# A change to a kernel

A Trainium2 kernel in raw Bass for eight cores. Each change is traced through the code before it is run; then its result is given, and at the end why.

## The inputs

From the reference program:

~~~python
D_MODEL = 1024
BATCH = 1
SEQ = 1024
DEPTH = 1
HG_HEADS = 4
HG_DK = 128
HG_DV = 128
HG_W = HG_HEADS * HG_DK
HG_VW = HG_HEADS * HG_DV
HG_CHUNK = 64
SB_HEADS = 8
SB_DH = 64
SB_W = SB_HEADS * SB_DH
DA_HEADS = 4
DA_DH = 64
DA_DV = 2 * DA_DH
DA_QK = DA_HEADS * 2 * DA_DH
DA_W = DA_HEADS * DA_DV
REL_BUCKETS = 32
REL_MAX_DIST = 128
D_FF = 2816
CONV_W = 3
Q_BLOCK = 128
N_BRANCH = 3
RMS_EPS = 1e-6
IN_SPLITS = (HG_W, HG_W, HG_VW, HG_VW,
             SB_W, SB_W, SB_W,
             DA_QK, DA_QK, DA_W,
             N_BRANCH * D_MODEL)
IN_WIDTH = sum(IN_SPLITS)
kernel_name = 'hybrid_hgrn2_stickbreak_diffattn_block'
_drawn_inputs = setup_inputs
def setup_inputs(seed: int = 0) -> dict:
    key = jax.random.key(seed)
    ks = jax.random.split(key, 18)
    def nrm(k, shape, scale):
        return jax.random.normal(k, shape, jnp.float32) * scale
    ff2 = 2 * D_FF
    return {
        'x': nrm(ks[0], (BATCH, SEQ, D_MODEL), 1.0),
        'attn_norm_w': 1.0 + nrm(ks[1], (DEPTH, D_MODEL), 0.05),
        'w_in': nrm(ks[2], (DEPTH, D_MODEL, IN_WIDTH), D_MODEL ** -0.5),
        'hgrn_lower_bounds': nrm(ks[3], (DEPTH, HG_W), 0.5),
        'hgrn_onorm_w': 1.0 + nrm(ks[4], (DEPTH, HG_DV), 0.05),
        'w_hgrn_out': nrm(ks[5], (DEPTH, HG_VW, D_MODEL), HG_VW ** -0.5),
        'w_sb_out': nrm(ks[6], (DEPTH, SB_W, D_MODEL), SB_W ** -0.5),
        'diff_lambda': nrm(ks[7], (DEPTH, 4, DA_DH), 0.1),
        'diff_onorm_w': 1.0 + nrm(ks[8], (DEPTH, DA_DV), 0.05),
        'w_diff_out': nrm(ks[9], (DEPTH, DA_W, D_MODEL), DA_W ** -0.5),
        'rel_bias': nrm(ks[10], (REL_BUCKETS, DA_HEADS), 0.5),
        'w_out': nrm(ks[11], (DEPTH, D_MODEL, D_MODEL), D_MODEL ** -0.5),
        'ffn_norm_w': 1.0 + nrm(ks[12], (DEPTH, D_MODEL), 0.05),
        'w_up': nrm(ks[13], (DEPTH, D_MODEL, ff2), D_MODEL ** -0.5),
        'conv_w': nrm(ks[14], (DEPTH, CONV_W, ff2), CONV_W ** -0.5),
        'conv_b': nrm(ks[15], (DEPTH, ff2), 0.01),
        'w_down': nrm(ks[16], (DEPTH, D_FF, D_MODEL), D_FF ** -0.5),
        'final_norm_w': 1.0 + nrm(ks[17], (D_MODEL,), 0.05),
    }
def setup_inputs(seed=0):
    import zlib
    import numpy as np
    out = dict(_drawn_inputs(seed))
    spreads = {}
    factors = {'hgrn_onorm_w': 3.697, 'conv_b': 8.0, 'diff_onorm_w': 3.813, 'ffn_norm_w': 3.15}
    for name, (base, spread) in spreads.items():
        noise = np.random.default_rng([zlib.crc32(name.encode()), seed]).standard_normal(out[name].shape)
        drawn = base * np.exp(spread * noise) if base else spread * noise
        out[name] = __import__('jax').numpy.asarray(drawn.astype(out[name].dtype))
    for name, factor in factors.items():
        out[name] = (out[name] * factor).astype(out[name].dtype)
    return out
~~~

## The kernel

This version passes the check below. Parts that the changes do not touch are left out, as marked.

~~~python
from contextlib import ExitStack
import math
import numpy as np
import concourse.bass as bass
from concourse import mybir
F32 = mybir.dt.float32
F32R = mybir.dt.float32r
I32 = mybir.dt.int32
ALU = mybir.AluOpType
ACT = mybir.ActivationFunctionType
AX = mybir.AxisListType
CORES = 8
P = 128
S = 1024
D = 1024
KT = D // P
HALF = 512
NT = S // P
HALO = 2
HALO_ROWS = 32
NQ = P + HALO
OWN = slice(HALO, NQ)
HEADS = 4
DH = 64
BT = 512 // P
LEVELS = 7
STEPS = LEVELS + 1
FT = 2816 // P
# ... lines 29 to 33 left out
QK_SCALE = DH ** -0.5
HG_SCALE = P ** -0.5
LAM_INIT = 0.8 - 0.6 * math.exp(0.0)
BUCKETS, MAX_DIST = 32, 128
# ... lines 38 to 47 left out
OWN_FIRST, OWN_BETWEEN = 4, 3
X_SLOT = (0, 1, 2, 3, 4, 2, 3, 0)
NORMS = (2, 3, 0, 4, 1, 5, 6, 7)
PAST = S - P
ASC = S + 1
DESC = 2 * P - 1
ROW = ASC + DESC
ROW_PART = -(-ROW // ROW_GROUPS)
HG, SB, DA = range(3)
LEFT, RIGHT, BOTH = range(3)
W_IN = {"hq": 0, "hf": 4, "hv": 8, "hg": 12, "sq": 16, "sk": 20, "sv": 24, "dq": 28, "dk": 32, "dv": 36, "gate": 40}
SLOTS, LATE_SLOTS = 4, 3
RAW_SLOTS, W_RAW, K_RAW, V_RAW, A_RAW = 9, 8, 8, 2, 4
BANKS = 4
# ... lines 62 to 79 left out
    for kind, args in mlp_sequence():
        units.append(("up", args[0] + FT * args[1]) if kind == "up" else ("down", args[0]))
    return units
UNITS = make_units()
AT = {u: n for n, u in enumerate(UNITS)}
def own_after(q):
    units = [(kind, u) for kind in "QG" for u in range(4)]
    at = q - OWN_FIRST
# ... lines 88 to 100 left out
    add = lambda kind, args, unit, parts=KT: groups.append((kind, args, AT[unit], parts))
    values = lambda b, w: [add("V", (b, half, i), ("in", W_IN[w] + 2 * (half == RIGHT))) for half, i in value_order(b)]
# ... lines 103 to 106 left out
        for kind, u in own_after(q):
# ... lines 108 to 136 left out
GROUPS = make_groups()
GROUP_AT = {(kind, args): g for g, (kind, args, _, _) in enumerate(GROUPS)}
def last_unit(g, part):
    kind, args, unit, parts = GROUPS[g]
# ... lines 141 to 145 left out
    if kind in ("F", "K"):
# ... lines 147 to 150 left out
def used_events():
    at = {AT["down", f]: ("down_ps", f + 1) for f in range(FT)}
# ... lines 153 to 156 left out
USED = used_events()
# ... lines 158 to 164 left out
LATE = SPLIT_OF[AT["down", 0]]
def before(i):
    size, first = (SLOTS, 0) if i < LATE else (LATE_SLOTS, LATE)
    return SPLITS[i - size] if i - size >= first else None
# ... lines 169 to 172 left out
def count_to(by, engine, i):
    return sum(by(m) == engine for m in range(i + 1))
def is_plain(g):
    kind, args = GROUPS[g][:2]
# ... lines 177 to 190 stand in the diff
    waiting, consumed = [], set()
    def parts_of(*names, together=1):
        out = []
        for first in range(0, len(names), together):
            block = names[first:first + together]
            counts = [1 if name[0] == "down" else GROUPS[GROUP_AT[name]][3] for name in block]
            for part, name in [(part, name) for part in range(counts[0]) for name in block]:
# ... lines 198 to 201 left out
                unit, count = (AT["down", name[1][0]], 1) if down else (GROUPS[g][2], last_unit(g, part))
# ... lines 203 to 205 left out
                at = state["split"]
                if state["part"] - state["hi"] >= HI_GAP and at < len(SPLITS):
                    if state["used"] > (AT["branch", DA, KT // 2 - 1] if before(at) is None else before(at)):
                        steps.append(("hi", at))
                        waiting.append((state["part"] + (LO_LAG if at >= LATE else 0), at))
# ... lines 211 to 218 left out
    def run(parts, between=()):
        between = list(between)
        for n, steps in enumerate(parts):
            while between and between[0][0] <= n:
                order.append(between.pop(0)[1])
            order.extend(steps)
        order.extend(step for _, step in between)
    def wide(steps):
        return [(at if at <= 16 else 16 + (at - 16) // 2 if at <= 112 else at - 48, step) for at, step in steps]
    values = lambda b: parts_of(*[("V", (b, half, i)) for half, i in value_order(b)])
# ... lines 229 to 231 left out
    for q in range(CHUNKS):
# ... lines 233 to 236 left out
        at = lambda n, *steps: [(n, step) for step in steps]
# ... lines 238 to 278 left out
    run(values(SB), wide(
        [(3, ("hg_state", 2)), (20, ("hg_halo", 2)), (20, ("hg_turn", 3))] + levels[:1]
        + levels[1:2] + [(30, ("hg_state", 3))] + levels[2:4] + [(41, ("hg_halo", 3))] + levels[4:]))
    order.append(("sb_setup",))
# ... lines 283 to 290 stand in the diff
    da = [(4, ("da_bias",)), (5, ("da_halo", 0)), (4, ("da_halo_exp",)), (9, ("da_logits", 0, 0)), (3, ("da_halo_norm",)),
          (6, ("da_logits", 0, 1)), (4, ("da_exp", 0)), (6, ("da_halo", 1)), (10, ("da_comb", 0)), (21, ("da_turn", 0))]
# ... lines 293 to 296 left out
    da += [(6, ("da_pv", HEADS - 1)), (6, ("fin", DA, 0)), (8, ("fin_mm", DA)), (6, ("fin", DA, 1))]
# ... lines 298 to 307 left out
    run(parts_of(*[("out", (d,)) for d in range(BANKS, KT)]))
    order.append(("norm2",))
    sequence = mlp_sequence()
    run(parts_of(*sequence[:BANKS], together=2))
    mlp = parts_of(*sequence[BANKS:])
    run(mlp, [(len(mlp) - at, ("up_tail", 2 * FT + n)) for n, at in enumerate((3,))])
    order.append(("norm3",))
    assert not waiting
    return order
# ... lines 317 to 329 stand in the diff
def make_places():
    step_at = {}
    for at, step in enumerate(ORDER):
        step_at[step] = at
    group_end = {}
    for g, (_, _, unit, parts) in enumerate(GROUPS):
# ... lines 336 to 343 left out
    for count, at in ((RAW_SLOTS, lambda i: 0),
                      (W_RAW, lambda i: group_end[SPLITS[LATE - SLOTS + i // 2]]),
                      (K_RAW, lambda i: step_at["da_logits", HEADS - 1, 1]),
                      (V_RAW, lambda i: step_at["da_pv", HEADS - 1]),
                      (A_RAW, lambda i: step_at["evac", GROUP_AT["y", (DA, KT - 1)]])):
# ... lines 349 to 351 left out
    places, issue, last = [], [], 0
    for n in range(len(UNITS)):
        at, slot = min(free)
        free.remove((at, slot))
        last = max(last, at, step_at["norm", 2] if n == SLOTS else step_at["norm", 0] if n == SLOTS + OWN_BETWEEN else 0)
# ... lines 357 to 362 left out
    eng.matmul(out, a_hi, b_hi, start=start, stop=False, skip_group_check=True)
    eng.matmul(out, a_hi, b_lo, start=False, stop=False, skip_group_check=True)
    return eng.matmul(out, a_lo, b_hi, start=False, stop=stop, skip_group_check=True)
def f32(ap):
    return ap.bitcast(F32)
def at_least(eng, sem, value):
    if value > 0:
        eng.wait_ge(sem, value)
# ... lines 371 to 376 left out
v_hi values_out q_hi zeroed
sg_ok abs_ok exp_ok lnf_ok logf_ok tiny_ok scan_ok arg_ok hg_x vrow_ps vrow_ok turned newest_ok
# ... lines 379 to 385 stand in the diff
c0_ok c1_ok silu_ok a_ok a_hi a_lo down_ps sq3_ok mean3_ok ln3_ok r3_ok yw3_ok y3_dve y3_act stored
"""
def program(nc, dram, out):
    with ExitStack() as outer:
# ... lines 390 to 392 left out
        bias_rows = nc.dram_tensor("bias_rows", [HEADS, ROW], F32).ap()
        def sb(ctx, name, shape, dt=F32):
            return ctx.enter_context(nc.sbuf_tensor(name, shape, dt))
        stay = outer
        with ExitStack() as early:
            W = sb(early, "W", [P, SLOTS, 2, KT, P], F32R)
# ... lines 399 to 419 left out
        region_a, region_b = ExitStack(), ExitStack()
# ... lines 421 to 431 left out
        with ExitStack() as hg:
# ... lines 433 to 438 left out
            sg, later = oT[HG], oT[SB][:].rearrange("p h q -> p (h q)")
            q4 = later[:, 0:HEADS * P].rearrange("p (h t) -> p h t", h=HEADS)
            q_halo = later[:, HEADS * P:HEADS * NQ].rearrange("p (h t) -> p h t", h=HEADS)
# ... lines 442 to 444 left out
            levels = sb(hg, "hg_levels", [P, STEPS, P], I32)
            by_head = lambda ap: ap.rearrange("p (h t) -> p h t", h=HEADS)
# ... lines 447 to 463 stand in the diff
        region_a.close()
        da_q = sb(region_a, "da_q", [P, HEADS, 2, NQ], F32R)
        hq = sb(region_a, "da_hq", [P, HEADS, HALO_ROWS])
        bias = sb(region_a, "da_bias", [P, 2, S])
        bias_h = sb(region_a, "da_bias_h", [P, S])
        lg = sb(region_a, "da_lg", [P, 2, S])
        lgh = sb(region_a, "da_lgh", [P, S])
        wT = sb(region_a, "da_wT", [P, NT, NQ])
        wf = sb(region_a, "da_wf", [P, NT, 8])
# ... lines 473 to 504 left out
        ps = [outer.enter_context(nc.psum_tensor(f"ps{i}", [P, 2 * HALF], F32)) for i in range(4)]
        bank = lambda b: ps[b // 2][:, (b % 2) * HALF:(b % 2 + 1) * HALF]
        T0, T1 = ps[2], ps[3]
# ... lines 508 to 510 left out
        g_of = lambda kind, *args: GROUP_AT[kind, args]
        root_at = lambda q: 2 + q if q < RAW_CHUNKS else q % 2
        past_k = g_of("K", DA, 3, 1) + 1
        lead = lambda ap: ap.rearrange("p h q -> p (h q)")
        halves = lambda ap, l: ap.rearrange("p (b two t) -> p b two t", two=2, t=P >> (l + 1))
        xslot = lambda l: (hge[:, 0:HALF], hge[:, HALF:S], logf[:, 0:HALF])[l % 3]
        kq = logf[:, HALF:S]
# ... lines 518 to 533 stand in the diff
            eng.wait_ge(s["zc_dve" if masked else "zc_act"], count)
        def raw_of(n):
            slot = PLACES[n]
            for tiles, count in ((raw, RAW_SLOTS), (raw_w, W_RAW), (raw_k, K_RAW), (raw_v, V_RAW), (raw_a, A_RAW)):
                if slot < count:
                    return tiles[:, slot]
                slot -= count
        def x_of(q):
            return xr[X_SLOT[q]][:]
        def x_loaded(eng, q):
            eng.wait_ge(x_in[X_SLOT[q]], 16 if q < X_SLOTS else 32)
        def raw_loaded(eng, n):
            eng.wait_ge(raw_in[n % IN_FLIGHT], 16 * (n // IN_FLIGHT + 1))
        def split_wait(eng, i):
            engine = lo_by(i)
            eng.wait_ge(s[f"lo_{engine}"], count_to(lo_by, engine, i))
        def out_wait(eng, g):
            count = sum(is_plain(n) == is_plain(g) for n in range(g + 1))
            eng.wait_ge(s["values_out" if is_plain(g) else "evacuated"], count)
        def used_wait(eng, n):
            signal, count = USED[n]
# ... lines 555 to 569 left out
        def _(sp):
# ... lines 571 to 616 left out
            for at, step in enumerate(ORDER):
# ... lines 618 to 631 left out
                elif kind == "da_load":
                    sp.wait_ge(s["done"], past_k)
                    src = bias_rows[0, ASC:ASC + P]
                    src = bass.AP(src.tensor, src.offset, [[1, P], [ROW, HEADS], [1, P]])
# ... lines 636 to 640 left out
                    for r in range(4):
                        src = bias_rows[0, r % 2:r % 2 + PAST]
                        src = bass.AP(src.tensor, src.offset, [[ROW, HEADS], [1, PAST]])
# ... lines 644 to 662 left out
        def _(pool):
            pool.memset(ones[:], 1.0).then_inc(s["ones_ok"], 1)
            def copy(out_ap, in_ap):
                return pool.tensor_scalar(out_ap, in_ap, 1.0, 0.0, ALU.mult, ALU.add)
            def split_hi(n):
                if hi_by(n) == "pool":
                    make_hi(pool, n)
                    copy(ring(n, 0), raw_of(SPLITS[n])).then_inc(s["hi_pool"], 1)
            def split_lo(n):
                if lo_by(n) == "pool":
# ... lines 673 to 678 stand in the diff
                copy(bias[:, u % 2, 0:P], own_bias[:, u]).then_inc(s["pad_ok"], 1)
            for step in ORDER:
                kind, args = step[0], step[1:]
                if kind == "hi":
                    split_hi(args[0])
                elif kind == "lo":
                    split_lo(args[0])
                elif kind == "hg_gate":
# ... lines 687 to 691 left out
                    out_wait(pool, g_of("V", HG, RIGHT, 0))
                    copy(v_own[:], v_plain[:, 0, 0]).then_inc(s["zeroed"], 1)
                elif kind == "hg_diag":
                    pool.wait_ge(s["arg_ok"], HEADS)
                    pool.memset(suffix[:, 0:HALF], 0.0).then_inc(s["zeroed"], 1)
                elif kind == "sb_setup":
# ... lines 698 to 717 stand in the diff
                    pool.memset(bias_h[:, P:S], 0.0).then_inc(s["zeroed"], 1)
                    pool.memset(bias_h[:, 0:P], CAUSAL)
                elif kind == "da_bias":
                    pool.wait_ge(s["halo_in"], 16 * 5)
                    pool.tensor_tensor(bias_h[:, P:S], bias_h[:, P:S], pad[:, P:S], ALU.add).then_inc(s["pad_ok"], 1)
# ... lines 723 to 725 left out
                elif kind == "da_turn":
# ... lines 727 to 729 left out
                    at_least(pool, s["da_pv"], u)
                    copy(wT[:, :, 0:HALO], wf[:, :, u::HEADS]).then_inc(s["halo_put"], 1)
# ... lines 732 to 734 left out
        def _(act):
            act.preload_act_table_set(EXP_LN)
            def split_hi(n):
# ... lines 738 to 743 stand in the diff
                if kind == "V":
                    b, half, i = args
                    act.wait_ge(s["done"], g + 1)
                    if b == SB and (half, i) in ((LEFT, 0), (BOTH, 2)):
                        act.wait_ge(s["state_ps"], 2 if half == LEFT else HEADS)
                    if b == DA and i == 0:
                        act.wait_ge(s["pv_ok"], 2 * NB if half == LEFT else SB_STEPS)
                    cols = value_cols(half)
                    ps_g = ps_g[:, 0:cols.stop - cols.start]
                    if b == SB and i == 0 and half == LEFT:
                        act.wait_ge(s["zeroed"], 2)
                    if b == HG and i < RAW_CHUNKS:
                        act.wait_ge(s["col_ok"], i + 1)
                        act.activation(v_plain[:, i, 0, cols], ps_g, ACT.Identity, scale=column[:, i:i + 1]).then_inc(s["values_out"], 1)
                    elif b != SB:
                        act.activation(v_plain[:, i, 0, cols], ps_g, ACT.Copy).then_inc(s["values_out"], 1)
                    else:
                        act.activation(v[:, i, 0, cols], ps_g, ACT.Copy).then_inc(s["v_hi"], 1)
                elif kind == "K":
                    b, u, h = args
                    act.wait_ge(s["done"], g + 1)
                    cols = slice(HALF * h, HALF * (h + 1))
# ... lines 766 to 772 stand in the diff
                elif kind == "F":
                    u, h = args
                    n = 2 * u + h
                    cols = slice(HALF * h, HALF * (h + 1))
                    act.wait_ge(s["done"], g + 1)
                    at_least(act, s["turned"], u)
                    act.activation(hge[:, cols], ps_g, ACT.Abs).then_inc(s["abs_ok"], 1)
                    act.wait_ge(s["abs_ok"], n + 1)
                    act.activation(hge[:, cols], hge[:, cols], ACT.Exp, scale=-1.0).then_inc(s["exp_ok"], 1)
                    act.wait_ge(s["exp_ok"], n + 1)
                    act.activation(hge[:, cols], hge[:, cols], ACT.Ln, bias=1.0).then_inc(s["lnf_ok"], 1)
                    if h == 1:
                        out_wait(act, g)
                        act.activation(f128[:, u:u + 1], logf[:, P:P + 1], ACT.Exp).then_inc(s["tiny_ok"], 1)
                        act.activation(k128[:, u:u + 1], hge[:, P:P + 1], ACT.Exp, scale=-1.0).then_inc(s["tiny_ok"], 1)
                        act.wait_ge(s["arg_ok"], u + 1)
                        act.activation(key4[:, u], hge[:, 0:P], ACT.Exp)
                        act.activation(hge[:, P:S], hge[:, P:S], ACT.Exp).then_inc(s["hg_x"], 1)
                elif kind == "Q" and args[0] == DA:
# ... lines 792 to 795 left out
                    for h in range(2):
                        rows = slice(DH * h, DH * (h + 1))
                        act.activation(hq[rows, u, HALO * h:HALO * (h + 1)], ps_g[rows, 0:HALO], ACT.Copy,
                                       scale=QK_SCALE).then_inc(s["q_hi"], 1)
# ... lines 800 to 805 left out
            def up(n):
                if n < 2 * FT:
# ... lines 808 to 812 left out
                    act.activation(c[:, f % C_SLOTS, i], bank(g % BANKS)[:, OWN], ACT.Identity, bias=taps[:, 3:4],
                                   scale=taps[:, 2:3]).then_inc(s["c0_ok"], 1)
# ... lines 815 to 819 left out
                if not odd and 0 <= f < FT:
                    act.wait_ge(s["a_ok"], f + 1)
                    act.activation(a_hl[:, f, 0], c[:, f % C_SLOTS, 0], ACT.Copy).then_inc(s["a_hi"], 1)
            def finish(b, part):
                n = 1 if b == HG else 2
                o, sq_b, r = fin_tiles(b)
                if part == 0 and b == HG:
                    act.wait_ge(s["inter_ps"], 1)
                    act.wait_ge(s["step_ps"], STEPS)
                    act.activation(o[:, :, OWN], by_head(bank(6)), ACT.Copy).then_inc(s["o_ok"], 1)
                    act.activation(o[:, :, 0:HALO], bank(7)[:, 2 * P:2 * P + 8].rearrange("p (h t) -> p h t", t=2),
                                   ACT.Copy).then_inc(s["o_ok"], 1)
# ... lines 832 to 840 left out
                for i in range(2):
                    act.activation(r[:, 2 * i:2 * i + 2], bank(4 + i)[:, 0:2 * NQ].rearrange("p (h q) -> p h q", h=2), ACT.Ln,
# ... lines 843 to 870 stand in the diff
                    act.wait_ge(s["pv_ok"], i + 1)
                    for h in range(2):
                        rows, cols = slice(DH * h, DH * (h + 1)), slice(NQ * h, NQ * (h + 1))
                        act.activation(oT[SB][rows, u], bank(7)[rows, cols], ACT.Copy).then_inc(s["so_hi"], 1)
            for step in ORDER:
                kind, args = step[0], step[1:]
                if kind == "hi":
# ... lines 878 to 1007 left out
        def _(dve):
# ... lines 1009 to 1127 left out
            def keep(n):
# ... lines 1129 to 1133 left out
                mask = LEVELS if n == 0 else n - 1
                dve.copy_predicated(score, levels[:, mask:mask + 1].to_broadcast([P, HEADS, P]),
                                    by_head(bank(4 + n % 2))).then_inc(s["keep_ok"], 1)
            def exponent(l):
# ... lines 1138 to 1145 left out
                dve.tensor_tensor(blocks(xslot(l)), cum, cum[:, :, h - 1:h].to_broadcast([P, HALF // (2 * h), 2 * h]),
                                  ALU.subtract).then_inc(s["lev_d"], 1)
# ... lines 1148 to 1150 left out
                dve.tensor_tensor(d[:, :, 1], d[:, :, 1], halves(flat(q4), l)[:, :, 1], ALU.mult).then_inc(s["lev_x"], 1)
            def finish(b, part):
# ... lines 1153 to 1161 left out
                if b == HG:
                    dve.wait_ge(s["sg_ok"], 1)
                    dve.tensor_tensor(r, r, sg[:], ALU.mult).then_inc(s["fin_rg"], 1)
                    dve.wait_ge(s["fin_rg"], 1)
# ... lines 1166 to 1200 stand in the diff
            def negate_max(u):
                dve.wait_ge(s["lg_ok"], 1 + 4 * u + 4)
                dve.tensor_tensor(mx, half_mx[:, 0], half_mx[:, 1], ALU.max).then_inc(s["mx_ok"], 1)
                dve.wait_ge(s["mx_ok"], u + 1)
                dve.tensor_scalar(nm, mx, -1.0, None, ALU.mult).then_inc(s["nm_ok"], 1)
            def difference(u):
# ... lines 1207 to 1210 left out
                dve.tensor_tensor(rl, rs[:, 1:2], neg_lam, ALU.mult).then_inc(s["comb_ok"], 1)
                dve.tensor_scalar(lg[:, 0], lg[:, 0], rs[:, 0:1], None, ALU.mult).then_inc(s["comb_ok"], 1)
# ... lines 1213 to 1351 left out
        def _(pe):
# ... lines 1353 to 1362 left out
            def part_of(g, part):
# ... lines 1364 to 1378 left out
                elif kind == "V":
# ... lines 1380 to 1382 left out
                    rows = key_rows(i) if b == SB else slice(P * i, P * (i + 1))
                    slot = SPLIT_OF[n] % SLOTS
                    tiles = 4 if half == BOTH else 2
                    w_hi, w_lo = (W[:, slot:slot + tiles, w, part] for w in range(2))
# ... lines 1387 to 1414 left out
            def down(f):
                n, last = AT["down", f], f == FT - 1
# ... lines 1417 to 1419 left out
                for half in range(2):
                    cols = slice(HALF * half, HALF * (half + 1))
                    w_hi, w_lo = (flat(ring(n, part))[:, cols] for part in range(2))
                    mm = product(pe, T1[:, cols], a_hl[:, f, 0], a_hl[:, f, 1], w_hi, w_lo, False, last)
                    if half == 1 or last:
                        mm.then_inc(s["down_ps"], 1)
            def split_wait_all(n):
# ... lines 1427 to 1470 stand in the diff
                    pe.wait_ge(s["w_lo"], i + 1)
                    if b == 0:
# ... lines 1473 to 1479 stand in the diff
            for step in ORDER:
                kind, args = step[0], step[1:]
# ... lines 1482 to 1485 left out
                elif kind == "column":
# ... lines 1487 to 1489 left out
                    for i in range(partials(q)):
                        mm = pe.matmul(bank(6 + q)[:, 0:1], sq[:, q, i], ones[:, 0:1], start=i == 0, stop=i == partials(q) - 1,
                                       skip_group_check=True)
# ... lines 1493 to 1501 left out
                elif kind == "rows":
                    pe.wait_ge(s["rows_in"], 64)
                    pe.wait_ge(s["ln_ok"], CHUNKS)
                    for i in range(ROW_GROUPS):
                        rows, count = slice(BUCKETS * i, BUCKETS * (i + 1)), min(ROW - ROW_PART * i, ROW_PART)
# ... lines 1507 to 1595 left out
                elif kind == "da_halo":
                    pe.wait_ge(s["comb_ok"], 4)
                    pe.wait_ge(s["bias_own"], 1)
                    for i in range(NT):
                        mm = pe.matmul(bank(7)[:, 8 * i:8 * (i + 1)], lgh[:, P * i:P * (i + 1)], pick, start=True, stop=True,
                                       skip_group_check=True)
                    mm.then_inc(s["halo_turned"], 1)
                elif kind == "da_logits":
# ... lines 1604 to 1606 left out
                    for q_part, k_part in ((0, 0), (0, 1), (1, 0)):
                        for i in range(2):
                            rows = slice(DH * i, DH * (i + 1))
# ... lines 1610 to 1621 left out
                elif kind == "da_pv":
# ... lines 1623 to 1627 left out
                    if u == 0:
                        out_wait(pe, g_of("V", DA, RIGHT, NT - 1))
                    for j in range(NT):
                        mm = pe.matmul(bank(6)[:, 0:NQ], v_plain[:, j, 0, cols], wT[:, j], start=j == 0, stop=j == NT - 1,
                                       skip_group_check=True)
                    mm.then_inc(s["da_pv"], 1)
                elif kind == "norm2":
# ... lines 1635 to 1639 left out
                    for d in range(KT):
                        pe.matmul(T1[:, P * d:P * (d + 1)], x2[:, d, OWN], ident[:], start=P * d % HALF == 0, stop=False,
                                  skip_group_check=True)
def host_constants():
    i = np.arange(P)
# ... lines 1645 to 1658 stand in the diff
    scaled = np.log(np.maximum(n, 1).astype(np.float32) / exact) / math.log(MAX_DIST / exact)
    large = np.minimum(exact + (scaled * (BUCKETS - exact)).astype(np.int32), BUCKETS - 1)
    bucket = np.where(n < exact, n, large)
    hot = (np.arange(BUCKETS)[:, None] == bucket[None, :]).astype(np.float32)
    row_mask = np.ascontiguousarray(np.broadcast_to(np.where(dist < 0, CAUSAL, 0).astype(np.float32), (HEADS, ROW)))
    level = np.zeros((P, STEPS, P), np.int32)
    for l in range(LEVELS):
        h = P >> (l + 1)
        level[:, l] = (key // (2 * h) == query // (2 * h)) & (key % (2 * h) < h) & (query % (2 * h) >= h)
# ... lines 1668 to 1680 left out
def kernel(**inputs):
# ... lines 1682 to 1689 left out
    weights = np.stack([tiles["branch", u[1]][u[2]] if u[0] == "branch" else tiles[u[0]][u[1]] for u in UNITS])
# ... lines 1691 to 1705 left out
        first = P * core
        earlier = x[:first][::-1]
        rows = np.concatenate([x[first:first + P], earlier, np.zeros((PAST - first, D), x.dtype)])
        own = np.concatenate([rows[P:P + HALO][::-1], rows[:P]])
# ... lines 1710 to 1720 left out
    own = [r.results[core]["out0"] for core in range(CORES)]
    return np.ascontiguousarray(np.concatenate(own))[None]
~~~

## The check

Each version is built for the chip and then run in the instruction-level simulator with its race detector on. The run must end, and the outputs must be finite and agree with the reference within bounds. A version can fail by a data race, a semaphore race, a deadlock, NaN or inf, wrong values, a read of memory that it has not written, or a refusal by the build. The simulator fills memory that was never written with NaN and refuses most reads of bytes that still belong to an earlier tile.

## Change 1, to the kernel above

~~~diff
--- before.py
+++ after.py
@@ -177,14 +177,9 @@
     return (kind == "V" and args[0] != SB) or (kind == "K" and args[0] == SB)
 HI_GROUPS = [g for g, group in enumerate(GROUPS) if group[0] in "VK" and not is_plain(g)]
 def key_rows(j):
-    if j in (0, NT - 1):
-        return slice(P * j, P * (j + 1))
-    first = P + 2 * P * ((j - 1) // 2) + (j - 1) % 2
-    return slice(first, first + 2 * P - 1, 2)
-def tiles_in(k):
-    return len(SB_BLOCKS[k % NB])
-def paired(k):
-    return sum(tiles_in(n) == 2 for n in range(k + 1))
+    return slice(P) if j == 0 else slice(P + j - 1, S, PAST_TILES)
+def chained(k):
+    return sum(n % NB > 0 for n in range(k + 1))
 def make_order():
     order = []
     state = {"split": 0, "used": 0, "part": 0, "hi": 0}
@@ -283,8 +278,8 @@
     run(parts_of(("Q", (SB, 0)), ("K", (SB, 0, 0)), ("K", (SB, 0, 1))))
     for u in range(1, 4):
         run(parts_of(("K", (SB, u, 0)), ("Q", (SB, u)), ("K", (SB, u, 1))),
-            [(at, ("sb", NB * (u - 1) + b)) for b, at in enumerate((2, 6, 11, 17, 21))])
-    run(values(DA), [(at, ("sb", NB * 3 + b)) for b, at in enumerate((5, 14, 23, 31, 39, 46, 52, 58, 64, 70))])
+            [(at, ("sb", NB * (u - 1) + b)) for b, at in enumerate((3, 9, 15, 20))])
+    run(values(DA), [(at, ("sb", NB * 3 + b)) for b, at in enumerate((4, 13, 22, 31, 38, 44, 50, 55, 60, 65))])
     run(parts_of(*[("K", (DA, u, h)) for u in range(4) for h in range(2)]))
     order.append(("da_load",))
     run(parts_of(*[("Q", (DA, u)) for u in range(4)]))
@@ -317,13 +312,14 @@
 HI_GAP = 3
 DA_FIRST, DA_REST = 24, 24
 LO_LAG = 8
-SB_BLOCKS = ((0,), (1, 2), (3, 4), (5, 6), (7,))
-NB = len(SB_BLOCKS)
+NB = NT // 2
 SB_STEPS = HEADS * NB
+PAST_TILES = NT - 1
 MASKED = 2
-TRI, REST, W_EXP, W_LO, PV = 2, 3, 3, 4, 5
+OWN_TRI, OWN_ARG, OWN_REST = 1, 2, 3
+NEAR, W_LAG, PV = 1, 5, 6
 SIG_TILES = ((0, 2 * KT), (2 * KT, 3 * KT))
-NZ, NE, NS, NW = 5, 2, 3, 3
+NZ, NE, NW = 6, 2, 3
 C_SLOTS = 4
 SILU_LAG, A_LAG, A_HI_LAG, A_LO_LAG = 1, 1, 2, 2
 ORDER = make_order()
@@ -379,7 +375,7 @@
 xT_ok state_ps s129_ok s128_ok halo_ps kq_ok step_ps lev_d lev_e lev_x keep_ok
 qe_e qe_ok inter_ps intra_ps o_ok
 fin_sq fin_ss fin_ln fin_r fin_rg fin_o
-mask_ok z_ok zc_dve zc_act cap_ok e_ok l_ok sp_ok both_ok near_ok sp_hi sp_lo tri_ok rest_ok sarg_ok w_ok w_hi w_lo pv_ok so_hi
+mask_ok z_ok zc_dve zc_act cap_ok e_ok l_ok sp_ok half_ok sum_ok near_ok sp_hi sp_lo own_ps own_arg rest_ok past_ps f_ok x_ok w_ok w_hi w_lo pv_ok so_hi
 row_ps row_ok rows_out lam_step flip_ps bias_own pad_ok lg_ps lg_ok mx_ok nm_ok p_ok comb_ok w_ready
 halo_turned halo_copied halo_put da_turned wT_act wT_dve da_pv da_o
 sig_ok m_sum sq2_ok ss2_ok ln2_ok r2_ok h2_ok
@@ -447,17 +443,18 @@
             score = by_head(suffix[:, 0:HALF])
             hg_o = by_head(hge[:, 0:HEADS * NQ])
         q_sb = sb(region_b, "sb_q", [P, 2, NQ])
-        masks = sb(region_b, "sb_masks", [P, 5, P], F32R)
-        negmask = sb(region_b, "sb_negmask", [P, 3, NQ])
+        masks = sb(region_b, "sb_masks", [P, 3, P], F32R)
+        negmask = sb(region_b, "sb_negmask", [P, 2 * MASKED, NQ])
         with ExitStack() as scratch:
             k_sb = sb(scratch, "k_sb", [P, 2, S])
             zc = sb(scratch, "sb_zc", [P, NZ, 2, 2 * NQ])
             e = sb(scratch, "sb_e", [P, NE, 2, 2 * NQ])
-            sp_hl = sb(scratch, "sb_sp", [P, NS, 2, 2 * NQ], F32R)
+            sp_hl = sb(scratch, "sb_sp", [P, 2, 2, 2 * NQ], F32R)
+            far = sb(scratch, "sb_far", [P, 2 * NQ])
             w_hl = sb(scratch, "sb_w", [P, NW, 2, 2, 2 * NQ], F32R)
         with ExitStack() as scratch:
             sb(scratch, "below_masks", [P, 2 * S])
-            mask_raw = sb(scratch, "sb_mask_raw", [P, 5, P])
+            mask_raw = sb(scratch, "sb_mask_raw", [P, 3, P])
         k01 = sb(region_b, "k01", [P, 2, 2, S], F32R)
         k23 = sb(region_b, "k23", [P, 2, 2, S], F32R)
         region_b.close()
@@ -518,16 +515,10 @@
         flat = lambda ap: ap.rearrange("p c t -> p (c t)")
         def ring(i, part):
             return W[:, i % SLOTS, part] if i < LATE else W_late[:, (i - LATE) % LATE_SLOTS, part]
-        def last_use(eng, k):
-            if k % NB < NB - 1:
-                eng.wait_ge(s["rest_ok"], sum(n % NB < NB - 1 for n in range(k + 1)))
-            else:
-                eng.wait_ge(s["tri_ok"], k + 1)
-        def of_tiles(ap, k):
-            return ap[:, 0:tiles_in(k)]
-        def logits(k):
-            n = tiles_in(k)
-            return T0.rearrange("p (h n) -> p h n", h=2)[:, :, 0:n * NQ].rearrange("p h (t q) -> p t h q", t=n)
+        def logits():
+            return T0.rearrange("p (h n) -> p h n", h=2)[:, :, 0:2 * NQ].rearrange("p h (t q) -> p t h q", t=2)
+        def later_tiles(ap, k):
+            return ap[:, 1:2] if k % NB == 0 else ap
         def logits_wait(eng, k):
             masked = k % NB < MASKED
             count = sum((n % NB < MASKED) == masked for n in range(k + 1))
@@ -673,6 +664,10 @@
                     hi_wait(pool, n)
                     pool.tensor_tensor(ring(n, 1), raw_of(SPLITS[n]), f32(ring(n, 0)),
                                        ALU.subtract).then_inc(s["lo_pool"], 1)
+            def split_sums(at, sums, count):
+                copy(sp_hl[:, at, 0], sums).then_inc(s["sp_hi"], 1)
+                pool.wait_ge(s["sp_hi"], count)
+                pool.tensor_tensor(sp_hl[:, at, 1], sums, f32(sp_hl[:, at, 0]), ALU.subtract).then_inc(s["sp_lo"], 1)
             def head_bias(u):
                 pool.wait_ge(s["head_in%d" % (u % 2)], 16 * (u // 2 + 1))
                 pool.tensor_tensor(bias[:, u % 2, P:S], bias[:, u % 2, P:S], pad[:, P:S], ALU.add)
@@ -698,20 +693,22 @@
                     pool.wait_ge(s["fin_o"], 1)
                     pool.wait_ge(s["sb_const_in"], 32)
                     copy(masks[:], mask_raw[:]).then_inc(s["mask_ok"], 1)
-                elif kind == "sb":
+                elif kind == "sb" and args[0] < SB_STEPS:
                     k = args[0]
-                    if k < SB_STEPS:
-                        pool.wait_ge(s["sp_ok"], k + 1)
-                        total = e[:, k % NE, tiles_in(k) - 1]
-                        if tiles_in(k) == 2:
-                            pool.tensor_tensor(total, total, e[:, k % NE, 0], ALU.add).then_inc(s["both_ok"], 1)
-                            pool.wait_ge(s["both_ok"], paired(k))
-                        if k >= NS:
-                            last_use(pool, k - NS)
-                        copy(sp_hl[:, k % NS, 0], total).then_inc(s["sp_hi"], 1)
-                        pool.wait_ge(s["sp_hi"], k + 1)
-                        pool.tensor_tensor(sp_hl[:, k % NS, 1], total, f32(sp_hl[:, k % NS, 0]),
-                                           ALU.subtract).then_inc(s["sp_lo"], 1)
+                    u, b = divmod(k, NB)
+                    e_k, e_before = e[:, k % NE], e[:, (k - 1) % NE]
+                    pool.wait_ge(s["sp_ok"], k + 1)
+                    if b == 0:
+                        at_least(pool, s["rest_ok"], u)
+                        split_sums(0, e_k[:, 0], 2 * u + 1)
+                    else:
+                        pool.tensor_tensor(e_k[:, 0], e_k[:, 0], e_before[:, 1], ALU.add).then_inc(s["half_ok"], 1)
+                        pool.wait_ge(s["half_ok"], chained(k))
+                        pool.tensor_tensor(e_k[:, 1], e_k[:, 1], e_k[:, 0], ALU.add).then_inc(s["sum_ok"], 1)
+                    if b == NB - 1:
+                        pool.wait_ge(s["sum_ok"], chained(k))
+                        at_least(pool, s["past_ps"], u)
+                        split_sums(1, e_k[:, 1], 2 * u + 2)
                 elif kind == "da_load":
                     pool.wait_ge(s["done"], past_k)
                     pool.memset(hq[:], 0.0)
@@ -738,6 +735,26 @@
                 if hi_by(n) == "act":
                     make_hi(act, n)
                     act.activation(ring(n, 0), raw_of(SPLITS[n]), ACT.Copy).then_inc(s["hi_act"], 1)
+            def keys_out(u, h, ps_g):
+                past = k_sb[:, u % 2, P:S].rearrange("p (j n) -> p n j", j=PAST_TILES)
+                if h == 0:
+                    act.activation(k_sb[:, u % 2, 0:P], ps_g[:, 0:P], ACT.Copy)
+                first = 0 if h == 0 else HALF - P
+                last = first + (HALF - P if h == 0 else HALF)
+                at = first
+                while at < last:
+                    n, j = divmod(at, PAST_TILES)
+                    whole = (last - at) // PAST_TILES if j == 0 else 0
+                    src = ps_g[:, at + P - HALF * h:]
+                    if whole:
+                        out = act.activation(past[:, n:n + whole], src[:, 0:whole * PAST_TILES].rearrange("p (n j) -> p n j", j=PAST_TILES),
+                                             ACT.Copy)
+                        at += whole * PAST_TILES
+                    else:
+                        count = min(PAST_TILES - j, last - at)
+                        out = act.activation(past[:, n, j:j + count], src[:, 0:count], ACT.Copy)
+                        at += count
+                return out
             def evacuate(g):
                 kind, args = GROUPS[g][:2]
                 ps_g = bank(g % BANKS)
@@ -766,7 +783,7 @@
                     if b == SB:
                         act.wait_ge(s["fin_o"], 1)
                         at_least(act, s["z_ok"], NB * (u - 1))
-                        act.activation(k_sb[:, u % 2, cols], ps_g, ACT.Copy).then_inc(s["values_out"], 1)
+                        keys_out(u, h, ps_g).then_inc(s["values_out"], 1)
                     else:
                         act.wait_ge(s["pv_ok"], SB_STEPS)
                         act.activation(keys(u)[:, 0, cols], ps_g, ACT.Copy).then_inc(s["v_hi"], 1)
@@ -843,28 +860,36 @@
                                    bias=eps, scale=1.0 / P).then_inc(s["fin_ln"], 1)
                 act.wait_ge(s["fin_ln"], 2 * n)
                 act.activation(r, r, ACT.Exp, scale=-0.5).then_inc(s["fin_r"], 1)
+            def weights(n):
+                act.wait_ge(s["near_ok"], n + 1)
+                if n % NB == 0:
+                    act.wait_ge(s["own_arg"], n // NB + 1)
+                act.activation(zc[:, n % NZ], zc[:, n % NZ], ACT.Exp).then_inc(s["x_ok"], 1)
             def stick(k):
+                if k % NB == OWN_ARG and k < SB_STEPS:
+                    weights(k - OWN_ARG)
+                if 0 <= k - NEAR < SB_STEPS and (k - NEAR) % NB:
+                    weights(k - NEAR)
                 if k < SB_STEPS and k % NB >= MASKED:
                     act.wait_ge(s["z_ok"], k + 1)
                     at_least(act, s["w_lo"], k - NZ + 1)
-                    out = of_tiles(zc[:, k % NZ], k).rearrange("p t (h q) -> p t h q", h=2)
-                    act.activation(out, logits(k), ACT.Copy).then_inc(s["zc_act"], 1)
-                i = k - W_EXP
-                if 0 <= i < SB_STEPS:
-                    act.wait_ge(s["sarg_ok"], i + 1)
-                    w = of_tiles(zc[:, i % NZ], i)
-                    act.activation(w, w, ACT.Exp).then_inc(s["w_ok"], 1)
-                if k < SB_STEPS:
-                    act.wait_ge(s["cap_ok"], k + 1)
-                    e_k = of_tiles(e[:, k % NE], k)
-                    act.activation(e_k, e_k, ACT.Exp).then_inc(s["e_ok"], 1)
-                    act.wait_ge(s["e_ok"], k + 1)
-                    act.activation(e_k, e_k, ACT.Ln, bias=1.0).then_inc(s["l_ok"], 1)
-                i = k - W_EXP
+                    out = zc[:, k % NZ].rearrange("p t (h q) -> p t h q", h=2)
+                    act.activation(out, logits(), ACT.Copy).then_inc(s["zc_act"], 1)
+                i = k - W_LAG
                 if 0 <= i < SB_STEPS:
                     act.wait_ge(s["w_ok"], i + 1)
                     at_least(act, s["pv_ok"], i - NW + 1)
-                    act.activation(of_tiles(w_hl[:, i % NW, 0], i), w, ACT.Copy).then_inc(s["w_hi"], 1)
+                    act.activation(w_hl[:, i % NW, 0], zc[:, i % NZ], ACT.Copy).then_inc(s["w_hi"], 1)
+                if k < SB_STEPS:
+                    act.wait_ge(s["cap_ok"], k + 1)
+                    act.activation(e[:, k % NE], e[:, k % NE], ACT.Exp).then_inc(s["e_ok"], 1)
+                    act.wait_ge(s["e_ok"], k + 1)
+                    act.activation(e[:, k % NE], e[:, k % NE], ACT.Ln, bias=1.0).then_inc(s["l_ok"], 1)
+                if k % NB == 0 and 0 < k <= SB_STEPS:
+                    u = k // NB - 1
+                    act.wait_ge(s["past_ps"], u + 1)
+                    at_least(act, s["w_ok"], NB * u)
+                    act.activation(far[:], bank(6)[:, 0:2 * NQ], ACT.Exp, scale=-1.0).then_inc(s["f_ok"], 1)
                 i = k - PV
                 if i >= 0 and i % NB == NB - 1:
                     u = i // NB
@@ -1166,35 +1191,42 @@
                 onorm = hg_onorm if b == HG else da_onorm
                 dve.scalar_tensor_tensor(out=oT[b][:], in0=o, scalar=onorm, in1=r, op0=ALU.mult, op1=ALU.mult).then_inc(s["fin_o"], 1)
             def stick(k):
+                u, b = divmod(k, NB)
+                i = k - W_LAG
+                if 0 <= i < SB_STEPS:
+                    dve.wait_ge(s["x_ok"], i + 1)
+                    dve.wait_ge(s["f_ok"], i // NB + 1)
+                    w = later_tiles(zc[:, i % NZ], i)
+                    others = far[:].rearrange("p (o n) -> p o n", o=1).to_broadcast([P, 1 if i % NB == 0 else 2, 2 * NQ])
+                    dve.tensor_tensor(w, w, others, ALU.mult).then_inc(s["w_ok"], 1)
+                if b == OWN_ARG and k < SB_STEPS:
+                    own = zc[:, (k - OWN_ARG) % NZ, 0]
+                    dve.wait_ge(s["own_ps"], u + 1)
+                    dve.tensor_tensor(own, own, bank(6)[:, 0:2 * NQ], ALU.subtract).then_inc(s["own_arg"], 1)
                 if k < SB_STEPS:
-                    z, e_k = of_tiles(zc[:, k % NZ], k), of_tiles(e[:, k % NE], k)
-                    if k % NB < MASKED:
+                    z, e_k, n = zc[:, k % NZ], e[:, k % NE], k - NE
+                    if b < MASKED:
                         dve.wait_ge(s["z_ok"], k + 1)
                         dve.wait_ge(s["sb_const_in"], 32)
                         at_least(dve, s["w_lo"], k - NZ + 1)
-                        n = tiles_in(k)
-                        mask = negmask[:, k % NB:k % NB + n].rearrange("p t (o q) -> p t o q", o=1).to_broadcast([P, n, 2, NQ])
-                        dve.tensor_tensor(z.rearrange("p t (h q) -> p t h q", h=2), logits(k), mask, ALU.add).then_inc(s["zc_dve"], 1)
+                        mask = negmask[:, 2 * b:2 * b + 2].rearrange("p t (o q) -> p t o q", o=1).to_broadcast([P, 2, 2, NQ])
+                        dve.tensor_tensor(z.rearrange("p t (h q) -> p t h q", h=2), logits(), mask, ALU.add).then_inc(s["zc_dve"], 1)
                     logits_wait(dve, k)
-                    at_least(dve, s["sp_lo"], k - NE + 1)
-                    at_least(dve, s["near_ok"], paired(k - NE))
+                    if n >= 0:
+                        dve.wait_ge(s["near_ok"], n + 1)
+                        at_least(dve, s["sum_ok"], chained(n + 1))
+                        dve.wait_ge(s["sp_lo"], 2 * (n // NB) + (2 if n % NB == NB - 1 else 1))
                     dve.tensor_scalar(e_k, z, EXP_CAP, None, ALU.min).then_inc(s["cap_ok"], 1)
-                i = k - TRI + 1
-                if 0 <= i < SB_STEPS and tiles_in(i) == 2:
-                    dve.wait_ge(s["both_ok"], paired(i))
-                    dve.tensor_tensor(zc[:, i % NZ], zc[:, i % NZ], e[:, i % NE], ALU.subtract).then_inc(s["near_ok"], 1)
-                i = k - TRI
+                i = k - NEAR
                 if 0 <= i < SB_STEPS:
-                    dve.wait_ge(s["tri_ok"], i + 1)
-                    at_least(dve, s["near_ok"], paired(i))
-                    z_i = of_tiles(zc[:, i % NZ], i)
-                    later = bank(6)[:, 0:2 * NQ].rearrange("p (o n) -> p o n", o=1).to_broadcast([P, tiles_in(i), 2 * NQ])
-                    dve.tensor_tensor(z_i, z_i, later, ALU.subtract).then_inc(s["sarg_ok"], 1)
-                i = k - W_LO
+                    dve.wait_ge(s["sp_ok"], i + 1)
+                    at_least(dve, s["sum_ok"], chained(i))
+                    z_i, e_i = later_tiles(zc[:, i % NZ], i), later_tiles(e[:, i % NE], i)
+                    dve.tensor_tensor(z_i, z_i, e_i, ALU.subtract).then_inc(s["near_ok"], 1)
+                i = k - W_LAG
                 if 0 <= i < SB_STEPS:
                     dve.wait_ge(s["w_hi"], i + 1)
-                    hi, lo = (of_tiles(w_hl[:, i % NW, part], i) for part in range(2))
-                    dve.tensor_tensor(lo, of_tiles(zc[:, i % NZ], i), f32(hi), ALU.subtract).then_inc(s["w_lo"], 1)
+                    dve.tensor_tensor(w_hl[:, i % NW, 1], zc[:, i % NZ], f32(w_hl[:, i % NW, 0]), ALU.subtract).then_inc(s["w_lo"], 1)
                 if k < SB_STEPS:
                     dve.wait_ge(s["l_ok"], k + 1)
                     dve.tensor_tensor(e_k, e_k, z, ALU.max).then_inc(s["sp_ok"], 1)
@@ -1427,44 +1459,41 @@
                 for k in ({n, n - 1} if n else {n}):
                     split_wait(pe, k)
             def stick(k):
+                u, b = divmod(k, NB)
+                later = bank(6)[:, 0:2 * NQ]
+                def sums(mask, at, start, stop):
+                    for part in range(2):
+                        mm = pe.matmul(later, masks[:, mask], sp_hl[:, at, part], start=start and part == 0, stop=stop and part == 1,
+                                       skip_group_check=True)
+                    return mm
                 if k < SB_STEPS:
-                    u, b = divmod(k, NB)
                     if b == 0:
                         out_wait(pe, g_of("Q", SB, u))
-                        out_wait(pe, g_of("K", SB, u, 0))
-                    if b == NB // 2:
                         out_wait(pe, g_of("K", SB, u, 1))
                     if k == 0:
                         pe.wait_ge(s["fin_ln"], 2)
                         pe.wait_ge(s["mask_ok"], 1)
                     else:
                         logits_wait(pe, k - 1)
-                    for n, j in enumerate(SB_BLOCKS[b]):
+                    for n in range(2):
+                        j = 2 * b + n
                         for h in range(2):
                             rows = slice(DH * h, DH * (h + 1))
-                            mm = pe.matmul(bank(4 + h)[:, NQ * n:NQ * (n + 1)], k_sb[rows, u % 2, key_rows(j)], q_sb[rows, u % 2],
+                            mm = pe.matmul(bank(4 + h)[:, NQ * n:NQ * (n + 1)], k_sb[rows, u % 2, P * j:P * (j + 1)], q_sb[rows, u % 2],
                                            start=True, stop=True, skip_group_check=True)
                     mm.then_inc(s["z_ok"], 1)
-                later = bank(6)[:, 0:2 * NQ]
-                i = k - REST
-                if 0 <= i < SB_STEPS and i % NB < NB - 1:
-                    pe.wait_ge(s["sarg_ok"], i + 1)
-                    for part in range(2):
-                        mm = pe.matmul(later, masks[:, 1 if i % NB == 0 else 3], sp_hl[:, i % NS, part], start=False, stop=False,
-                                       skip_group_check=True)
-                    mm.then_inc(s["rest_ok"], 1)
-                i = k - TRI
-                if 0 <= i < SB_STEPS:
-                    b = i % NB
-                    pe.wait_ge(s["sp_lo"], i + 1)
-                    if i == 0:
+                if b == 0 and 0 < k <= SB_STEPS:
+                    pe.wait_ge(s["sp_lo"], 2 * u)
+                    sums(2, 1, False, True).then_inc(s["past_ps"], 1)
+                if b == OWN_TRI and k < SB_STEPS:
+                    pe.wait_ge(s["sp_lo"], 2 * u + 1)
+                    if u == 0:
                         pe.wait_ge(s["o_ok"], 3)
-                    if b == 0:
-                        at_least(pe, s["sarg_ok"], i)
-                    for part in range(2):
-                        mm = pe.matmul(later, masks[:, (0, 2, 2, 2, 4)[b]], sp_hl[:, i % NS, part], start=b == 0 and part == 0,
-                                       stop=b == NB - 1 and part == 1, skip_group_check=True)
-                    mm.then_inc(s["tri_ok"], 1)
+                    at_least(pe, s["f_ok"], u)
+                    sums(0, 0, True, False).then_inc(s["own_ps"], 1)
+                if b == OWN_REST and k < SB_STEPS:
+                    pe.wait_ge(s["own_arg"], u + 1)
+                    sums(1, 0, False, False).then_inc(s["rest_ok"], 1)
                 i = k - PV
                 if i >= 0:
                     u, b = divmod(i, NB)
@@ -1473,7 +1502,8 @@
                         at_least(pe, s["so_hi"], 2 * u)
                         out_wait(pe, g_of("V", SB, *((BOTH, NT - 1) if u < 2 else (RIGHT, 1))))
                     cols = slice(P * u, P * (u + 1))
-                    for n, j in enumerate(SB_BLOCKS[b]):
+                    for n in range(2):
+                        j = 2 * b + n
                         mm = product(pe, bank(7)[:, 0:2 * NQ], v[:, j, 0, cols], v[:, j, 1, cols], w_hl[:, i % NW, 0, n],
                                      w_hl[:, i % NW, 1, n], j == 0, j == NT - 1)
                     mm.then_inc(s["pv_ok"], 1)
@@ -1645,14 +1675,13 @@
     key, query = i[:, None], i[None, :]
     eye = np.eye(P, dtype=np.float32)
     own = (key >= query).astype(np.float32)
-    past = (key <= query).astype(np.float32)
     strict = (key < query).astype(np.float32)
-    neg = np.zeros((P, 3, NQ), np.float32)
+    neg = np.zeros((P, 2 * MASKED, NQ), np.float32)
     neg[:, 0, 0:HALO] = NEG
     neg[:, 0, HALO:] = np.where(key >= query, NEG, 0)
     neg[0, 1, 0:HALO] = NEG
     neg[0, 2, 0] = NEG
-    sb = np.stack([own, 1 - own, strict, 1 - strict, past], axis=1).astype(np.float32)
+    sb = np.stack([own, 1 - own, strict], axis=1).astype(np.float32)
     dist = np.concatenate([np.arange(-1, S), np.arange(P - 1, -P, -1)])
     n = np.maximum(dist, 0)
     exact = BUCKETS // 2
~~~

### Trace

1. The diff, hunk by hunk.
 - `key_rows`: stride-7 past tiles; `tiles_in`/`paired` become `chained`.
 - `make_order`: positions of the `("sb", n)` steps, four per head (NB = 4), ten in the last run.
 - Constants: NB 5→4, SB_STEPS 16, NEAR 1, W_LAG 5, PV 6, OWN_TRI/OWN_ARG/OWN_REST 1/2/3, NZ 5→6; NS removed.
 - Semaphore names: adds half_ok, sum_ok, own_ps, own_arg, past_ps, f_ok, x_ok; drops both_ok, tri_ok, sarg_ok.
 - Tiles: masks 5→3, negmask 3→4, zc six slots, sp_hl two, new `far`.
 - `last_use`, `of_tiles` removed; `logits()` now always two tiles; `later_tiles` added.
 - Pool: `split_sums` and a running sum within each partition over e.
 - ACT: `keys_out` writes permuted k_sb; `weights`; `stick` reordered.
 - DVE `stick`: own_arg, near, multiplication by `far`.
 - PE `stick`: bank 6 sums, plain tile columns of k_sb.
 - Host: four negmask tiles, three masks.

2. Key layout. `slice(P + j - 1, S, PAST_TILES)` puts past key 7n+j-1 on partition n of tile j, with 896/7 = 128 rows. In `keys_out` with h=0, past indices 0..383 are copied: 54 whole groups (378), then `count = min(7, 6)` = 6. With h=1, first=384 gives n=54, j=6, count 1, and 385 = 55·7 leaves 73 whole groups, ending at 896. The source offset is 384+128-512 = 0. Both sides agree with tile columns `P * j:P * (j + 1)`. No gap remains unwritten.

3. Is the arithmetic the same function? Own tile: `own` is key >= query, so bank 6 holds the inclusive sum. `1 - own` then completes the own total, and `strict` adds earlier partitions of the past. `far` is exp of minus that, and past weights are exp(z - inclusive chain)·far. Masked halo keys: past key 0 is tile 1 partition 0 (`neg[0, 1, 0:HALO]`), and past key 1 is tile 2 partition 0 (`neg[0, 2, 0]`). Steps 0 and 1 use mask tiles 0..1 and 2..3. Values hold.

4. Space. A zc slot is 2·260·4 = 2080 B: +2080. sp_hl loses 2080, far adds 1040, negmask +520, masks -1024. Net growth is about half a KiB at most. The total cannot be formed from printed lines.

5. Pool chain. Can `e_before[:, 1]` be read before its sum lands? Step k+1 waits `sp_ok` ≥ k+2. DVE raises that after its near for i=k, which waits `sum_ok` for `chained(k)`. So the sum is complete, and the completion goes through a semaphore. Within a step, `half_ok` orders the second add. Slot reuse at k waits near_ok n+1, sum_ok chained(n+1) and sp_lo for n = k-2, which covers all readers. The two sp_hl slots are guarded by `rest_ok` ≥ u and `past_ps` ≥ u.

6. Bank 6. Own sum at b=1 (own_ps), DVE read (own_arg), rest at b=3 after `own_arg`, past at the next head's b=0, ACT read (f_ok), and the following start waits `at_least(pe, s["f_ok"], u)`. PE writes and the DVE/ACT reads alternate through completion semaphores. No collision, and no second group uses this bank meanwhile.

7. Order of x_ok. Per head, ACT calls weights(4u) then weights(4u+1) at step 4u+2, weights(4u+2) at 4u+3, weights(4u+3) at 4u+4. The count follows n, so DVE's `x_ok` ≥ i+1 means what it says. The remaining question is whether ACT's early `weights` can always be satisfied.

8. ACT against DVE, first trips.
 Step 0: ACT calls no weights; b=0 is masked, so DVE writes zc_dve, then cap; ACT does Exp and Ln.
 Step 1: ACT has k-NEAR=0 and 0 % 4 = 0, so no weights. DVE: zc_dve, cap, near(0), so near_ok = 1.
 Step 2, ACT program order: `weights(k - OWN_ARG)` is weights(0), needing near_ok ≥ 1 (met) and own_arg ≥ 1. DVE supplies own_arg at the top of its step 2, after own_ps from PE step 1. It passes.
 Next, `if 0 <= k - NEAR < SB_STEPS and (k - NEAR) % NB`: 1 % 4 = 1, so weights(1) begins with `act.wait_ge(s["near_ok"], n + 1)`, i.e. near_ok ≥ 2. Only after it does ACT reach `act.activation(out, logits(), ACT.Copy).then_inc(s["zc_act"], 1)` for k=2.

9. Who raises near_ok to 2? DVE near(1), at DVE step 2 under `i = k - NEAR`. In DVE program order this stands after the block `logits_wait(dve, k)` ... `tensor_scalar(e_k, z, EXP_CAP, ...)`. For k=2, `masked = k % NB < MASKED` is 2 < 2, false, so the wait is on `zc_act`, with count 1 (of n = 0, 1, 2 only n=2 is unmasked). zc_act is still 0; its only printed increment is the ACT copy of step 2.

10. Can either side get past? ACT holds at near_ok ≥ 2 before issuing the copy; DVE holds at zc_act ≥ 1 before issuing near(1). Both waits sit in in-order streams; the Trainium skill describes the ScalarE and VectorE queues as strict FIFO. Neither near_ok nor zc_act has another printed increment. The calls to `stick` on ACT and DVE are in lines left out; each step's internal order is printed, and with k=2 issued on both, the cycle does not depend on timing. Pool and PE cannot help: PE step 2 already raised z_ok to 3 and then waits at step 3 in `logits_wait(pe, 2)`, also on zc_act.

11. Would masked steps escape? At k=4, weights(3) waits near(3) at DVE step 4, where b=0 is masked and DVE forms z itself, so no cycle arises there. Steps 2 and 3 of each head are the affected ones, and step 2 of head 0 comes first.

12. Weighing. Layout, values, bank 6 and the Pool chain close on printed lines. The ACT/DVE cycle at `("sb", 2)` is met on every schedule, before any stick-breaking output exists. The forecast is a deadlock: ACT waiting for near_ok 2, DVE for zc_act 1.

Verdict before the run: it deadlocks (chance of passing: 3 in 100).

### Result

The version deadlocked.

~~~text
DeadlockException: Deadlock detected!
simulate(): machine quiescent with 54 timeline(s) still parked — deadlock:
  core 0 I-1137: parked on SemWait { wait: SyncWait { sync_type: semaphore, id: 181, ant_name: Some("near_ok"), wait_mode: sem_ge_imm, wait_value: Some(2), wait_reg: None }, receive_overhead_ns: 8 }
  core 0 I-169: parked on SemWait { wait: SyncWait { sync_type: semaphore, id: 108, ant_name: Some("lo_pool"), wait_mode: sem_ge_imm, wait_value: Some(14), wait_reg: None }, receive_overhead_ns: 0 }
  core 0 I-2128: parked on SemWait { wait: SyncWait { sync_type: semaphore, id: 174, ant_name: Some("zc_act"), wait_mode: sem_ge_imm, wait_value: Some(1), wait_reg: None }, receive_overhead_ns: 11 }
[cut]
~~~

## Trying a fix

Trace steps 8 to 10 found this: I-1137 waits for near_ok 2 in ACT's `weights(1)`, and I-2128 for zc_act 1 in DVE's `logits_wait`. ACT must issue its copy before `weights`. The lo_pool wait is likely downstream; the message is cut.

~~~diff
--- before.py
+++ after.py
@@ -867,8 +867,4 @@
                 act.activation(zc[:, n % NZ], zc[:, n % NZ], ACT.Exp).then_inc(s["x_ok"], 1)
             def stick(k):
-                if k % NB == OWN_ARG and k < SB_STEPS:
-                    weights(k - OWN_ARG)
-                if 0 <= k - NEAR < SB_STEPS and (k - NEAR) % NB:
-                    weights(k - NEAR)
                 if k < SB_STEPS and k % NB >= MASKED:
                     act.wait_ge(s["z_ok"], k + 1)
@@ -876,4 +872,8 @@
                     out = zc[:, k % NZ].rearrange("p t (h q) -> p t h q", h=2)
                     act.activation(out, logits(), ACT.Copy).then_inc(s["zc_act"], 1)
+                if k % NB == OWN_ARG and k < SB_STEPS:
+                    weights(k - OWN_ARG)
+                if 0 <= k - NEAR < SB_STEPS and (k - NEAR) % NB:
+                    weights(k - NEAR)
                 i = k - W_LAG
                 if 0 <= i < SB_STEPS:
~~~

At unmasked k the copy needs z_ok k+1 and the w_lo count k-5, which DVE reaches at step k-1. It then raises zc_act, DVE passes the cap and raises near_ok k, and `weights(k - 1)` proceeds. The order of x_ok is unchanged, and the six zc slots keep their reuse guard. The remaining risk is a second wait hidden so far, chiefly the DA value evacuations on pv_ok around left-out lines. The printed waits otherwise close. Chance of passing: 79 in 100.

The patched version passed the check.

The pass confirms that issuing the copy first breaks the cycle, and that no second wait, `pv_ok` included, blocks the simulated run; the patched version was not run on a chip. The patch cures the fault. `weights(0)` did not have to move. At step 2 it alone could have run ahead of the copy: `weights(k - NEAR)` at an unmasked step never could, with VectorE's order as it is. VectorE's `near` block could instead precede its logits wait; that version was not run. The message names no engine: zc_act 1 is also PE's wait in `logits_wait(pe, 2)`.

## Why change 1 failed

On an in-order engine, a wait must not stand ahead of the instruction that its own producer needs first. The Trainium skill's PSUM page calls the ScalarE and VectorE queues strict FIFO; the rest is the order of the code. Before the change ScalarE issued its copy first, and its Exp waited for `sarg_ok`, which VectorE raised one step earlier. A chip would hang on the same unmet semaphores; the failing version was not run there.

The trace in hindsight. Steps 8 to 10 decided it and hold. Recounts of steps 2 and 4 agree: 54 whole groups plus 6, then 1 plus 73; net space 536 bytes.

Step 10 rests on left-out lines for the calls, and its PE position at step 3 is likely rather than shown. Step 6's "no second group uses this bank meanwhile" rests partly on left-out PE lines, so step 12 claims too much where it says that bank 6 closes on printed lines. The patched version leaves the layout, sums, `far` and bank 6 code untouched, so its pass settles the doubt about bank 6 for the simulator only; it does not show where PE stood in the failing run.

To carry over. When a wait is moved to the top of a step on one in-order engine, check whether the engine that meets it must first pass a wait that is met, directly or through other engines, only by an instruction now behind the moved wait. Run the first step of each kind by hand, here masked and unmasked.
